# A change to a kernel

A Trainium2 kernel in raw Bass. Each change is traced through the code before it is run; then its result is given, and at the end why.

## The inputs

From the reference program:

~~~python
D_MODEL = 1024
BATCH = 1
SEQ = 256
DEPTH = 2
GRID_W = 64
CTX_LEN = 256
D_MIX = D_MODEL
F_GROUPS = 4
F_GROUP_DIM = 64
F_WIDTH = F_GROUPS * F_GROUP_DIM
MLA_HEADS = 8
QK_NOPE_DIM = 64
QK_ROPE_DIM = 32
V_HEAD_DIM = 64
MLA_WIDTH = MLA_HEADS * V_HEAD_DIM
Q_LORA_RANK = 256
KV_LORA_RANK = 128
CONV_WIDTH = D_MIX - F_WIDTH - MLA_WIDTH
CONV_KERNEL = 31
D_IN = F_WIDTH + Q_LORA_RANK + KV_LORA_RANK + QK_ROPE_DIM + 2 * CONV_WIDTH
SPLITS = (F_WIDTH,
          F_WIDTH + Q_LORA_RANK,
          F_WIDTH + Q_LORA_RANK + KV_LORA_RANK,
          F_WIDTH + Q_LORA_RANK + KV_LORA_RANK + QK_ROPE_DIM)
D_FF = 4 * D_MODEL
N_MOD = 6
ROPE_BASE = 10000.0
ROPE_AXIS_DIM = QK_ROPE_DIM // 2
ATTN_SCALE = (QK_NOPE_DIM + QK_ROPE_DIM) ** -0.5
Q_BLOCK = 128
EPS = 1e-6
DEPTH_2 = 1
N_BRANCH = 3
MIX_W = D_MODEL // 2
RWKV_HEAD = 64
RWKV_HEADS = MIX_W // RWKV_HEAD
RWKV_DECAY_RANK = 64
RWKV_A_RANK = 64
RWKV_G_RANK = 128
RWKV_GN_EPS = RWKV_HEAD * 1e-5
S5_GROUP = 16
def setup_inputs(seed=0):
    out = dict(first_inputs(seed))
    for name, value in second_inputs(seed + 1).items():
        if name != "x":
            out[name + "_2"] = value
    return out
def setup_inputs(seed=0):
    import zlib
    import numpy as np
    out = dict(_drawn_inputs(seed))
    spreads = {}
    factors = {'norm1_g': 3.886,
     'q_norm_g': 8.0,
     'kv_norm_g': 8.0,
     'b_dw': 8.0,
     'conv_ln_g': 4.95,
     'conv_ln_b': 8.0,
     'norm_mix_2': 3.165,
     'rw_w_up_2': 2.75,
     'rw_a0_2': 5.663,
     'rw_k_k_2': 64.0,
     'rw_k_a_2': 7.025,
     'rw_ln_w_2': 37.313,
     'rw_ln_b_2': 41.993,
     's5_a_re_2': 64.0,
     's5_a_im_2': 38.024,
     's5_b_re_2': 52.368,
     's5_b_im_2': 54.104,
     's5_c_re_2': 54.04,
     's5_c_im_2': 52.2,
     's5_log_step_2': 42.744,
     's5_b_glu_2': 64.0,
     'gla_norm_2': 7.646,
     'norm_mem_2': 8.0,
     'norm_xattn_2': 8.0,
     'norm_ffn_2': 17.091,
     'ffn_conv_b_2': 17.455,
     'norm_final_2': 7.968}
    for name, (base, spread) in spreads.items():
        noise = np.random.default_rng([zlib.crc32(name.encode()), seed]).standard_normal(out[name].shape)
        drawn = base * np.exp(spread * noise) if base else spread * noise
        out[name] = __import__('jax').numpy.asarray(drawn.astype(out[name].dtype))
    for name, factor in factors.items():
        out[name] = (out[name] * factor).astype(out[name].dtype)
    return out
~~~

## The kernel

This version passes the check below. Parts that the changes do not touch are left out, as marked.

~~~python
from contextlib import ExitStack
import numpy as np
import concourse.bass as bass
from concourse import mybir
F32 = mybir.dt.float32
ALU = mybir.AluOpType
ACT = mybir.ActivationFunctionType
AX = mybir.AxisListType.X
P = 128
T = 256
D = 1024
KD = D // P
LAYERS = 2
N_MOD = 6 * KD
HEADS, NOPE, ROPE, DV = 8, 64, 32, 64
DQ, DKV = 256, 128
DF = 256
DC = 256
TAPS = 31
PAD = TAPS // 2
F_COLS = 0
CQ_COLS = DF
CKV_COLS = CQ_COLS + DQ
KR_COLS = CKV_COLS + DKV
A_COLS = KR_COLS + ROPE
DFF = 4 * D
ATTN_SCALE = float(NOPE + ROPE) ** -0.5
MIX = 512
RH, RD = 8, 64
CHUNK = 64
NCH = T // CHUNK
S5G, S5C, S5N = 32, 16, 64
S5T = S5G * S5N // P
GH, GDK, GDV = 4, 64, 128
XH, XD = 4, 256
DFF2 = 2816
FT2 = DFF2 // P
RW0, S50, GLA0, GATE0 = 0, 1792, 2304, 3856
TILES_PER_CHUNK = 16
MOD_BLOCKS = N_MOD // 4
MOD_FIRST = 2 * KD // 4
CS_WIDE = 62
MOD_TURN_STEP = 13
MOD_READ_STEP = 15
MOD_STEP = {2: 0, 5: 1, 8: 2, 11: 3, 18: 4, 21: 5, 24: 6, 27: 7, 30: 8}
MOD_LATE = 9
WO_EARLY = 3
GATE_EARLY = 3
GLA_RAW = 3
X_CHUNK = 12
RW_ORDER = (12, 13, 4, 5, 6, 7, 0, 1, 2, 3, 8, 9, 10, 11)
RW_FIRST = 2
RW_BUFFERS = 4
RW_LAG = 4
EPS = 1e-6
Z_ORDER = (6, 7, 8, 9, 0, 1, 2, 3, 4, 5)
# ... lines 57 to 63 stand in the diff
BRANCH_ORDER = [(n, b) for n in range(3) for b in (1, 2)] + [(n, 0) for n in range(3)]
BRANCH_ORDER += [(n, b) for n in range(3, D // 128) for b in (1, 2, 0)]
LAG = 3
SUM_ORDER = (0, 1, 2, 3, 4, 6, 7, 8)
SUMMED = {0: 7, 1: 7, 2: 6, 3: 7, 4: 6, 6: 7, 7: 7, 8: 7}
SLOTS = 4
ROUND = 12582912.0
TWO_PI = 6.2831850
DECAY = float(np.exp(-0.5))
PAIRS1 = DFF // P // 2
PAIRS2 = KD // 2
PRODUCTS = (("a11", "b11"), ("a12", "b21"), ("s4", "b22"), ("s1", "t1"), ("s3", "t3"), ("s2", "t2"), ("a22", "t4"))
PLACE = {"p1": 0, "p2": 1, "p3": 2, "p5": 3, "p7": 4, "p6": 5, "p4": 6}
ROLES = {"a11": 0, "a12": 1, "s1": 2, "a22": 3}
SUMS = {"s2": 0, "s3": 1, "s4": 2}
def mlp_order(l):
    halves = 2 if l == 0 else 1
    per = PAIRS1 // halves
    out = []
    for hf in range(halves):
        out += [("m1", hf, p, 0, 1) for p in range(hf * per, hf * per + per)]
        out += [("m2", hf, p, g, per // 4) for p in range(PAIRS2) for g in range(per // 4)]
    return out
UP_RAW = 3
UP_SEVEN = tuple(range(UP_RAW, FT2, 2))
DOWN_PAIRS, DOWN_GROUPS = 3, 3
def ffn_order():
    out = [("up", 0, i, 0, 1) for i in UP_SEVEN]
    return out + [("dn", 0, p, g, DOWN_GROUPS) for p in range(DOWN_PAIRS) for g in range(DOWN_GROUPS)]
def down_rows(g):
    return min(4, FT2 // 2 - 4 * g)
def weight_stream():
    out = []
    def gemm(name, array, layer, rows, cols, n_tiles=None, r0=0, c0=0):
        for n in range(cols // P):
            for k in range(rows // P):
                out.append(((name, layer, n, k), array, layer, [(r0 + k * P, P, c0 + n * P, P)]))
    def z_tile(l, n, k):
        if n < 2:
            return [(k * P, P, CQ_COLS + n * P, P)]
        if n == 2:
            return [(k * P, P, CKV_COLS, P)]
        if n == 3:
            return [((4 * k + g) * P, P, KR_COLS, ROPE) for g in range(4)]
        if n < 6:
            return [(k * P, P, F_COLS + (n - 4) * P, P)]
        return [(k * P, P, A_COLS + (n - 6) * P, P)]
    def aligned():
        while len(out) % 4:
            out.append((("pad", len(out)), None, 0, []))
    def whole():
        while len(out) % TILES_PER_CHUNK:
            out.append((("pad", len(out)), None, 0, []))
    def mod(l, q, k0=0, k1=KD):
        aligned()
        for k in range(k0, k1):
            for j in range(4):
                out.append((("mod", l, q, k, j), "w_mod", l, [(k * P, P, (4 * q + j) * P, P)]))
    def keys(n0, n1):
        for n in range(n0, n1):
            for k in range(KD):
                out.append((("xk", 0, n, k), "xa_wkv_2", 0, [(k * P, P, n * P, P)]))
    def values(half):
        for k in range(KD):
            for j in range(4):
                out.append((("xv", half, j, k), "xa_wkv_2", 0, [(k * P, P, D + (4 * half + j) * P, P)]))
    mod(0, 0)
    keys(0, 2)
    mod(0, 1)
    keys(2, 6)
    mod(0, 2)
    keys(6, 8)
    values(0)
    mod(0, 3)
# ... lines 138 to 145 stand in the diff
                    for role in range(4):
                        for j in range(4):
                            k, n = j + 4 * (role % 2), item[role // 2]
                            out.append((("zq", 0, 0, p, 0, role, j), "w_in", 0, z_tile(0, n, k)))
# ... lines 150 to 158 stand in the diff
            if i == 1:
                mod(1, MOD_BLOCKS - 1, 4, KD)
        w = NOPE + ROPE
        for h in range(HEADS):
            for k in range(2):
                half = ROPE // 2
                c = h * w
                out.append((("q", l, h, k), "w_uq", l, [(k * P, P, c, w), (k * P, P, c + NOPE + half, half),
                                                       (k * P, P, c + NOPE, half)]))
        kv = NOPE + DV
        for i in range(HEADS // 2):
            out.append((("kn", l, i, 0), "w_ukv", l, [(0, P, 2 * i * kv, NOPE), (0, P, (2 * i + 1) * kv, NOPE)]))
        while len(out) % 4:
            out.append((("pad", len(out)), None, 0, []))
        for i in range(HEADS // 2):
            out.append((("v", l, i, 0), "w_ukv", l, [(0, P, 2 * i * kv + NOPE, DV), (0, P, (2 * i + 1) * kv + NOPE, DV)]))
        gemm("wf", "w_fourier", l, DF, DF)
        if l == 0:
            for q in range(MOD_LATE):
                mod(1, q)
        for n in range(WO_EARLY):
            for k in range(6):
                out.append((("wo", l, n, k), "w_o", l, [(k * P, P, n * P, P)]))
        gemm("pw2", "w_pw2", l, DC, DC)
        for n in range(KD):
            for k in range(6 if n < WO_EARLY else 0, KD):
                out.append((("wo", l, n, k), "w_o", l, [(k * P, P, n * P, P)]))
        whole()
        for i, (what, hf, p, g, n) in enumerate(mlp_order(l)):
            if l == 0 and i == 1:
                mod(1, MOD_LATE)
            for role in range(4):
                for j in range(4):
                    c = 2 * p + role // 2
                    if what == "m1":
                        r, array = j + 4 * (role % 2), "w_mlp1"
                    else:
                        r, array = 2 * (4 * (n * hf + g) + j) + role % 2, "w_mlp2"
                    out.append(((what, l, hf, p, g, role, j), array, l, [(r * P, P, c * P, P)]))
        if l == 0:
            mod(1, MOD_LATE + 1)
            mod(1, MOD_LATE + 2, 0, 4)
    def tiles(name, c0, order):
        for n in order:
            for k in range(KD):
                out.append(((name, 0, n, k), "w_in_2", 0, [(k * P, P, c0 + n * P, P)]))
    for k in range(KD // 4):
        out.append((("gkd", 0, 0, k), "w_in_2", 0, [((4 * k + g) * P, P, GLA0 + 1024, 16, 16 if g else 0) for g in range(4)]))
    tiles("glain", GLA0, (0, 1))
    for n in range(2):
        out.append((("gkup", 0, n, 0), "gla_gk_up_2", None, []))
    tiles("glain", GLA0, range(2, 8))
    tiles("s5in", S50, range(4))
    tiles("glago", GLA0 + 1024 + 16, range(4))
    tiles("rw", RW0, RW_ORDER)
    tiles("gateA", GATE0, range(GATE_EARLY))
    for n in range(4):
        out.append((("wa_up", 0, n, 0), "wa_up", None, []))
    gemm("g_up", "rw_g_up_2", 0, P, MIX)
    for n in range(GATE_EARLY, 14):
        for k in range(KD):
            out.append((("gateA", 0, n, k), "w_in_2", 0, [(k * P, P, GATE0 + n * P, P)]))
    for n in range(4):
        for k in range(4):
            out.append((("glu", 0, n, k), "s5_w_glu_2", 0, [(k * P, P, n * P, P)]))
        for k in range(KD):
            out.append((("gateB", 0, n, k), "w_in_2", 0, [(k * P, P, GATE0 + (14 + n) * P, P)]))
    gemm("gateC", "w_in_2", 0, D, 6 * P, c0=GATE0 + 18 * P)
    for n, b in BRANCH_ORDER:
        for k in range(4):
            out.append((("br", 0, n, 4 * b + k), "w_branch_2", b, [(k * P, P, n * P, P)]))
    gemm("wout", "w_out_2", 0, D, D)
    gemm("xq", "xa_wq_2", 0, D, D)
    gemm("xo", "xa_wo_2", 0, D, D)
    whole()
    for i in range(FT2):
        if i in UP_SEVEN:
            for role in range(4):
                for j in range(4):
                    r, c = j + 4 * (role % 2), (role // 2) * DFF2 + i * P
# ... lines 239 to 274 left out
NTAB_FIRST = sum(n for _, n in TABLES)
# ... lines 276 to 282 left out
def tables():
# ... lines 284 to 315 left out
    return np.concatenate([t[n] for n, _ in TABLES], 1).astype(np.float32)
def two_blocks(nc, weights, vectors, table_in, x_in, ctx_in, mem_in, c_in, s5b_in, s5c_in, out):
    stream = weight_stream()
    at = {key: i for i, (key, _, _, _) in enumerate(stream)}
    n_chunks = len(stream) // TILES_PER_CHUNK
    with ExitStack() as ctx:
# ... lines 322 to 383 left out
        quad_chunk = [at[(what, l, hf, p, g, 0, 0)] // TILES_PER_CHUNK for l, what, hf, p, g, _ in quads]
        quad_first = {(l, hf, what, p, g): n for n, (l, what, hf, p, g, _) in enumerate(quads)}
# ... lines 386 to 442 left out
        r_r, r_k, r_v, r_wg, r_lw, r_a, r_g, r_kk, _, r_e, r_at, r_kh, r_rt, r_a2, r_k2, r_bon = [page(i) for i in range(16)]
# ... lines 444 to 508 left out
                    else:
                        count[at_key] = count.get(at_key, 0) + 1
                        eng.wait_ge(s, count[at_key])
                elif key is None:
                    count[at_key] = count.get(at_key, 0) + 1
                return ins
            return did
        def side(l):
            return slice(0, 2 * T) if l == 0 else slice(T, 2 * T)
        def sides(l):
            return (0, 1) if l == 0 else (1,)
        def steps(l):
            q_tiles = range(4) if l == 0 else range(2, 4)
            return [(i, hh, qt) for i in range(HEADS // 2) for qt in q_tiles for hh in range(2)]
        def s5_turned_back(eng, n):
            eng.wait_ge(S["s5_states"], n + 1)
        def key_tiles(qt):
            return 2 if qt < 2 else 4
        kept_turns = nc.dram_tensor("kept_turns", (P, 4, 2, 4 * T), F32).ap()
        kept = nc.dram_tensor("kept_keys_values", (P, 4, 4 * T), F32).ap()
        block = ctx.enter_context(nc.Block())
        @block.tensor
        def _(pe):
            uses = [0] * 8
            turn = {"run": 0, "hold": 0, "mod": 0, "state": 0}
            pools = {"run": [0, 1, 2, 3, 4], "hold": [5, 6], "mod": [7]}
            state = {"chunk": -1, "owed": 0, "kept": None, "late": 0}
            def open_bank(key, pool="run"):
                b = pools[pool][turn[pool] % len(pools[pool])]
                turn[pool] += 1
                if uses[b]:
                    pe.wait_ge(bank_free[b], uses[b])
                uses[b] += 1
                plan[key] = (b, uses[b])
                return ps[:, b, :]
            def weight(key, wide=1):
                i = at[key]
                c, j = divmod(i, TILES_PER_CHUNK)
                if c == state["kept"] and wide == 1:
                    return ring[:, c % SLOTS, j, :]
                while state["chunk"] < c:
                    if state["chunk"] >= 0:
                        state["owed" if state["kept"] is None else "late"] += 1
                    state["chunk"] += 1
                    n = state["chunk"]
                    pe.wait_ge(landed[n % SLOTS], 16 * (n // SLOTS + 1))
                assert state["chunk"] == c
                if wide > 1:
                    assert j + wide <= TILES_PER_CHUNK
                    return ring[:, c % SLOTS, j:j + wide, :].rearrange("p a b -> p (a b)")
                return ring[:, c % SLOTS, j, :]
            def keep_chunk(key):
                weight(key)
                state["kept"] = at[key] // TILES_PER_CHUNK
            def give_back():
                state["owed"] += state["late"]
                state["kept"], state["late"] = None, 0
            def mm(o_, lhsT, rhs, start=True, stop=True, done=None):
                ins = nc.tensor.matmul(o_, lhsT, rhs, start=start, stop=stop, skip_group_check=True)
                if done is not None:
                    ins.then_inc(bank_full[plan[done][0]], 1)
                elif state["owed"]:
                    ins.then_inc(chunks_used, state["owed"])
                    state["owed"] = 0
            def gemm(name, l, n, K, rhs, o_, key, m=P, ready=None):
                for k in range(K):
                    if ready is not None:
                        ready(k)
                    w = weight((name, l, n, k))
                    mm(o_, w[:, 0:m], rhs(k), k == 0, k == K - 1, key if k == K - 1 else None)
            pe.wait_ge(S["first_loaded"], 48)
            ones = table("ones")
            def stat(key, K, src, ready, lhsT=None, open_=True, n=2 * T, c0=0):
                o_ = open_bank(key, "hold")
                for k in range(K):
                    ready(k)
                    mm(o_[:, c0:c0 + n], ones if lhsT is None else lhsT, src(k), k == 0, k == K - 1,
                       key if k == K - 1 else None)
            def mod_part(l, q):
                return (1, MOD_FIRST, MOD_BLOCKS) if q >= MOD_FIRST else (0, 0, MOD_FIRST)
            def mod_block(l, q, k0=0, k1=KD):
                part, first, end = mod_part(l, q)
                key = ("modp", l, part)
                if q == first:
                    open_bank(key, "mod")
                a = CS_WIDE - 32 - 2 * (q - first)
                for k in range(k0, k1):
                    g = k % 4
                    mm(bank(key)[32 * g:32 * g + 32, :], cs[:, k, a:a + 32], weight(("mod", l, q, k, 0), 4), q == first and k < 4,
                       q == end - 1 and k >= 4, key if q == end - 1 and k == KD - 1 else None)
            def mod_turn(l, part):
                taken(pe, ("modp", l, part))
                key = ("mod", l, part)
                o_ = open_bank(key, "mod")
                for j in range(4):
                    mm(o_[:, 32 * j:32 * j + 32], mod_rows[:, part, j * P:(j + 1) * P], table("pick")[:, 0:32], True, True,
                       key if j == 3 else None)
            def narrow(name, l, n, cols_, rhs, key, ready=None):
                for k in range(KD):
                    g = slice(32 * (k % 4), 32 * (k % 4) + 32)
                    if k % 4 == 0:
                        w = weight((name, l, n, k // 4))
                    if ready is not None:
                        ready(k)
                    mm(bank(key)[g, cols_], w[:, g], rhs(k), k < 4, k >= 4, key if k == KD - 1 else None)
            def kr_sum(l):
                taken(pe, ("z", l, 3))
                key = ("kr", l)
                o_ = open_bank(key)
                for g, c in ((2, 0), (3, ROPE // 2)):
                    mm(o_[32 * g:32 * g + 32, :], table("pick")[:, c:c + ROPE], z[:, 3, :], True, True, key if g == 3 else None)
            def norm_stat_step(key, norm, k, s, K=KD):
                n_sum = SUMMED[norm]
                if k < n_sum - 1:
                    return
                if k == n_sum - 1:
                    open_bank(key, "hold")
                    pe.wait_ge(S["square_sums"], SUM_ORDER.index(norm) + 1)
                    mm(bank(key)[:, s], ones, sq[:, 0, s], True, False)
                    return
                pe.wait_ge(S["squares"], KD * norm + (2 * k + 2 if norm == 4 else k + 1))
                mm(bank(key)[:, s], ones, sq[:, k, s], False, k == K - 1, key if k == K - 1 else None)
            open_bank(("mst", 0), "hold")
            for k in range(KD):
                pe.wait_ge(S["mem_squares"], k + 1)
                mm(bank(("mst", 0))[:, 0:T], ones, memsq[:, k, :], k == 0, k == KD - 1, ("mst", 0) if k == KD - 1 else None)
            def mem_keys(n0, n1):
                for n in range(n0, n1):
                    key = ("xk", n)
                    o_ = open_bank(key)
                    for k in range(KD):
                        pe.wait_ge(S["mem_ready"], k + 1)
                        mm(o_[:, 0:T], weight(("xk", 0, n, k)), memn[:, k, :], k == 0, k == KD - 1, key if k == KD - 1 else None)
            def mem_values(half, k0, k1):
                if k0 == 0:
                    for tt in range(2):
                        open_bank(("xv", half, tt))
                for k in range(k0, k1):
                    w = weight(("xv", half, 0, k), 4)
                    for tt in range(2):
                        mm(bank(("xv", half, tt)), memn[:, k, tt * P:(tt + 1) * P], w, k == 0, k == KD - 1,
                           ("xv", half, tt) if k == KD - 1 else None)
            pe.wait_ge(S["silu_c"], 2)
            mod_block(0, 0)
            mem_keys(0, 2)
            mod_block(0, 1)
            mem_keys(2, 6)
            mod_block(0, 2)
            mem_keys(6, 8)
            mem_values(0, 0, KD)
            for k in range(KD):
                norm_stat_step(("st", 0), 0, k, slice(0, 2 * T))
            mod_block(0, 3)
            mem_values(1, 0, 2)
            mod_turn(0, 0)
            mem_values(1, 2, KD)
            pe.wait_ge(S["tables_loaded"], 16)
            for l in range(LAYERS):
                s = side(l)
                if l == 1:
                    mod_block(1, MOD_LATE + 1)
                    mod_block(1, MOD_LATE + 2, 0, 4)
                def z_act(form, j, first):
                    if form in ("b11", "b21", "b22"):
                        return hT[:, j + (0 if form == "b11" else 4), half_b(0) if form == "b22" else half_a(0)]
                    f = ("t1", "t3", "t2", "t4").index(form)
                    if first and j == 0:
                        pe.wait_ge(S["z_forms"], f + 1)
                    return z_form[f][:, j, :]
                def z_quad(p):
                    n_quad = quad_first[0, 0, "zq", p, 0]
                    for i, (wf, af) in enumerate(PRODUCTS):
                        b, o = divmod(i * T, 512)
                        key = ("zq", 0, 0, p, b)
                        if o == 0:
                            open_bank(key)
                        for j in range(4):
                            r = z_act(af, j, n_quad == 0)
                            if wf in ROLES:
                                lhsT = weight(("zq", 0, 0, p, 0, ROLES[wf], j))
                            else:
                                lhsT = sums[:, n_quad % 2, SUMS[wf], j * P:(j + 1) * P]
                            if i == 2 and j == 0:
                                pe.wait_ge(S["quad_sums"], n_quad + 1)
                            mm(bank(key)[:, o:o + T], lhsT, r, o == 0 and j == 0, j == 3,
                               key if j == 3 and (o + T == 512 or i == 6) else None)
                def z_plain(n, first):
                    key = ("z", l, n)
                    sz = slice(0, 2 * T) if n in (2, 3) else s
                    o_ = open_bank(key)
                    def ready(k):
                        if first:
                            pe.wait_ge(S["h_ready"], KD * l + k + 1)
                        if n == 2 and l == 1:
                            pe.wait_ge(S["h_ctx_ready"], k + 1)
                    if n == 3:
                        narrow("z", l, n, sz, lambda k: hT[:, k, sz], key)
                    else:
                        gemm("z", l, n, KD, lambda k: hT[:, k, sz], o_[:, sz], key, ready=ready)
                def latent_sums():
                    pe.wait_ge(S["lora_squares"], 3 * l + 3)
                    o_ = open_bank(("stq", l), "hold")
                    for k in range(2):
                        mm(o_[:, s], ones, sq[:, k, s], k == 0, k == 1, ("stq", l) if k == 1 else None)
# ... lines 713 to 729 stand in the diff
                    if i == 2:
                        mod_block(1, MOD_LATE + 2, 4, KD)
                    if i == 4:
                        mod_turn(1, 1)
                    z_plain(n, i == 0)
                    if n == 4:
                        kr_sum(l)
                    if n == 3:
                        latent_sums()
                token_tiles = range(4) if l == 0 else range(2, 4)
                for tt in token_tiles:
                    key = ("ab", l, tt)
                    o_ = open_bank(key)
                    for c in range(2):
                        taken(pe, ("z", l, 4 + c) if l else ("zq", 0, 0, 2, 3))
                        mm(o_[:, c * 2 * P:(c + 1) * 2 * P], z[:, 4 + c, tt * P:(tt + 1) * P], table("dft"), True, True,
                           key if c == 1 else None)
                pe.wait_ge(S["cq_ready"], 2 * l + 2)
                for h in range(HEADS):
                    key = ("q", l, h)
                    o_ = open_bank(key)
                    gemm("q", l, h, 2, lambda k: z[:, k, s], o_[:, s], key)
                pe.wait_ge(S["ckv_ready"], l + 1)
                for i in range(HEADS // 2):
                    key = ("kn", l, i)
                    o_ = open_bank(key)
                    gemm("kn", l, i, 1, lambda k: z[:, 2, :], o_[:, :], key)
                for tt in range(4):
                    key = ("v", l, tt)
                    o_ = open_bank(key)
                    mm(o_[:, :], z[:, 2, tt * P:(tt + 1) * P], weight(("v", l, 0, 0), 4), True, True, key)
                def fy(c, l=l):
                    key = ("fy", l, c)
                    o_ = open_bank(key)
                    for sd in sides(l):
                        for j in range(2):
                            tt = 2 * sd + j
                            taken(pe, ("ab", l, tt))
                            for part, tb in ((0, "cn"), (1, "sn")):
                                last = sd == 1 and j == 1 and part == 1
                                mm(o_[:, sd * T:(sd + 1) * T], ab[:, tt, (2 * c + part) * P:(2 * c + part + 1) * P],
                                   table(tb)[:, j * T:(j + 1) * T], j == 0 and part == 0, j == 1 and part == 1,
                                   key if last else None)
                def wf(n, l=l):
                    key = ("wf", l, n)
                    o_ = open_bank(key)
                    gemm("wf", l, n, 2, lambda k: fyT[:, k, side(l)], o_[:, side(l)], key, ready=lambda k: taken(pe, ("fy", l, k)))
                if l == 0:
                    for c in range(2):
                        fy(c)
                    for n in range(2):
                        wf(n)
                todo = steps(l)
                pe.wait_ge(S["kr_spread"], l + 1)
                for j in range(len(todo) + LAG + 2):
                    if j < len(todo):
                        i, hh, qt = todo[j]
                        h = 2 * i + hh
                        taken(pe, ("q", l, h))
                        taken(pe, ("kn", l, i))
                        key = ("s", l, j)
                        o_ = open_bank(key)
                        mm(o_[:, 0:key_tiles(qt) * P], qT[0:96, h, qt * P:(qt + 1) * P], kT[0:96, h, 0:key_tiles(qt) * P],
                           True, True, key)
                    if l == 0 and j in MOD_STEP:
                        mod_block(1, MOD_STEP[j])
                    if l == 1 and j in FY_STEP:
                        fy(FY_STEP.index(j))
                    if 0 <= j - LAG < len(todo):
                        t = j - LAG
                        qt = todo[t][2]
                        key = ("t", l, t)
                        o_ = open_bank(key)
                        pe.wait_ge(S["prob_ready"], len(steps(0)) * l + t + 1)
                        for kt in range(key_tiles(qt)):
                            ins = nc.tensor.transpose(o_[:, kt * P:(kt + 1) * P], prob[:, t % 4, kt * P:(kt + 1) * P],
                                                      table("ident"))
                        ins.then_inc(bank_full[plan[key][0]], 1)
                    if l == 1 and j in WF_STEP:
                        wf(WF_STEP.index(j))
# ... lines 810 to 812 left out
                    if t >= 0 and t % 2 == 1:
                        i, _, qt = todo[t]
# ... lines 815 to 854 left out
                for n in range(KD + 2):
# ... lines 856 to 865 left out
                    if l == 0 and n >= KD:
                        mod_block(1, MOD_LATE, 4 * (n - KD), 4 * (n - KD) + 4)
                per = PAIRS1 // (2 if l == 0 else 1)
                def h_act(form, j, first, l=l):
                    if form == "b11":
                        if first:
                            pe.wait_ge(S["h_half"], (16 if l else 0) + j + 1)
                        return hT[:, j, half_a(l)]
                    if form in ("b21", "b22"):
                        if first:
# ... lines 876 to 878 left out
                    if first and j == 0:
                        pe.wait_ge(S["h_forms"], 4 * l + f + 1)
                    return h_form_tile(l, f, j)
                def hid_act(form, kp, hf, first, l=l):
                    w = width(l)
                    done = PAIRS1 * l + per * hf + kp + 1
                    if form in ("b11", "b21", "b22"):
                        if first and form == "b11":
# ... lines 887 to 889 left out
                    if first and form == "t1":
# ... lines 891 to 894 left out
                for what, hf, p, g, groups in mlp_order(l):
# ... lines 896 to 899 left out
                    for i, (wf, af) in enumerate(PRODUCTS):
# ... lines 901 to 926 left out
            def gate_tiles(count):
                for _ in range(count):
# ... lines 929 to 950 left out
            for part in range(2):
                key = ("sbt", part)
                o_ = open_bank(key)
                for g in range(4):
                    ins = nc.tensor.transpose(o_[:, g * P:(g + 1) * P],
                                              s5bb[:, part, 4 * g:4 * g + 4, :].rearrange("p n c -> p (n c)"), table("ident"))
# ... lines 957 to 967 left out
            def blocks(key, lhs, rhs, tiles):
                o_ = open_bank(key)
                for n, i in enumerate(tiles):
# ... lines 971 to 978 left out
            blocks(("gatt",), g_ki, g_qd, (0, 1))
            blocks(("gket",), g_ke, None, (0, 1))
# ... lines 981 to 993 left out
            for part in range(2):
                taken(pe, ("sbt", part))
            def s5_in(m):
# ... lines 997 to 999 left out
                for part in range(2):
                    for n in (2 * m, 2 * m + 1):
                        g, j = divmod(n, 4)
                        jp = slice(32 * j, 32 * j + 32)
                        mm(bank(("bu", n))[:, part * T:(part + 1) * T], s5bt[jp, part, g, :], s5u[jp, g, :], True, True,
                           ("bu", n) if part else None)
            def s5_out(m):
# ... lines 1007 to 1011 left out
                for part in range(2):
                    for n in (2 * m, 2 * m + 1):
                        j = n % 4
                        mm(bank(key)[32 * j:32 * j + 32, 0:T], s5c[:, part, n, :], s_s[n % 4][:, part, :], part == 0, part == 1,
                           key if j == 3 and part else None)
# ... lines 1017 to 1026 left out
            for i in range(2):
                for c in range(NCH):
                    cc = slice(c * CHUNK, (c + 1) * CHUNK)
                    for part in range(2 if c else 1):
                        for hh in range(2):
# ... lines 1032 to 1034 left out
                            lhsT, rhs = (g_s[hp, i, c, :], g_qd[hp, i, cc]) if part else (g_vt[hp, i, c, :], g_att[hp, i, cc])
                            mm(oo, lhsT, rhs, part == 0, part == 1 or c == 0, key if i == 1 and c == NCH - 1 and part else None)
# ... lines 1037 to 1082 left out
            for half in range(2):
                blocks(("vt", half), r_v, None, (2 * half, 2 * half + 1))
            gate_tiles(2)
            pe.wait_ge(S["rw_dve"], 5)
            def product(name, lhs, rhs, needs=()):
                for half in range(2):
                    for nd in needs:
                        taken(pe, (nd, half))
                    blocks((name, half), lhs, rhs, (2 * half, 2 * half + 1))
# ... lines 1092 to 1251 left out
            def seven(what, p, g, groups, rows, rhs):
                n_quad = quad_first[LAYERS, 0, what, p, g]
                for i, (wf, af) in enumerate(PRODUCTS):
# ... lines 1255 to 1302 left out
        def _(act):
# ... lines 1304 to 1340 left out
            def mod_rows_out(l, part):
                key = ("modp", l, part)
                finished(act, key)
                did(f(mod_rows[:, part, :], bank(key), ACT.Copy), key=key, wait=False)
# ... lines 1345 to 1368 left out
            for l in range(LAYERS):
# ... lines 1370 to 1396 left out
                if l == 0:
                    for item, _ in Z_FIRST:
                        if not isinstance(item, tuple):
                            z_out(item)
                            if item == 3:
                                latent_roots()
                            continue
                        p = item[0] // 2
                        first_product(0, "zq", 0, p)
                        taken(act, ("zq", 0, 0, p, 3))
                        for n in item:
# ... lines 1408 to 1412 left out
                for i, n in enumerate(Z_ORDER if l else ()):
# ... lines 1414 to 1446 left out
                for j in range(len(todo) + LAG):
# ... lines 1448 to 1454 left out
                    if l == 0 and MOD_STEP.get(j) == MOD_FIRST - 1:
# ... lines 1456 to 1564 left out
            for part in range(2):
                copied(("sbt", part), s5bt[:, part, :, :].rearrange("p g m -> p (g m)"), n=512)
# ... lines 1567 to 1573 left out
            def gates_(count):
                for _ in range(count):
# ... lines 1576 to 1713 left out
        def _(pool):
# ... lines 1715 to 1795 left out
        def _(dve):
# ... lines 1797 to 1799 left out
            def mods(l, part, n0, n1):
                key = ("mod", l, part)
# ... lines 1802 to 1865 left out
            def s5_inputs(part):
# ... lines 1867 to 1871 left out
                if part == 0:
# ... lines 1873 to 1876 left out
                elif part == 1:
# ... lines 1878 to 1949 left out
            mods(0, 0, 0, 4 * MOD_FIRST)
            for l in range(LAYERS):
# ... lines 1952 to 1993 left out
                for n, (tap, k) in enumerate(rest[:TAPS_EARLY[l]]):
# ... lines 1995 to 2021 left out
                mods(l, 1, 4 * MOD_FIRST, N_MOD)
# ... lines 2023 to 2035 left out
                for j in range(len(todo) + 1):
# ... lines 2037 to 2049 left out
                    if l == 0 and j == MOD_READ_STEP:
                        mods(1, 0, 0, 4 * MOD_FIRST)
# ... lines 2052 to 2083 left out
                first = quad_first[l, 0, "m1", 0, 0]
                end = first + len(mlp_order(l))
                for n, (what, hf, p, g, groups) in enumerate(mlp_order(l), first):
# ... lines 2087 to 2090 left out
                    if l == 0 and n == first + 1:
                        s5_turn_rate()
                    if l == 0 and n == first + 4:
# ... lines 2094 to 2098 left out
                    if l == 1 and n == first:
# ... lines 2100 to 2193 left out
            for n in range(S5T):
# ... lines 2195 to 2208 left out
                for part in range(2):
                    did(v.tensor_tensor_scan(s_w[n % 2][:, part, :], mag, bu[:, part, :], 0.0, ALU.mult, ALU.add),
                        "s5_scanned", wait=part == 1)
# ... lines 2212 to 2414 left out
        def _(sp):
# ... lines 2416 to 2507 left out
~~~

## The check

Each version is built for the chip and then run in the instruction-level simulator with its race detector on. The run must end, and the outputs must be finite and agree with the reference within bounds. A version can fail by a data race, a semaphore race, a deadlock, NaN or inf, wrong values, a read of memory that it has not written, or a refusal by the build. The simulator fills memory that was never written with NaN and refuses most reads of bytes that still belong to an earlier tile.

## Change 1, to the kernel above

~~~diff
--- before.py
+++ after.py
@@ -57,7 +57,7 @@
 TAPS_EARLY = (24, 34)
 TAPS_MIDDLE = (16, 16)
 TAPS_PARTS = (6, 20)
-Z_FIRST = ((6, 1), (7, 1), ((8, 9), 1), (2, 1), ((0, 1), 2), (3, 1), ((4, 5), 1))
+Z_FIRST = ((6, 2), (7, 3), ((8, 9), 3), (2, 2), ((0, 1), 3), (3, 0), ((4, 5), 3))
 Z_SEVEN = (4, 0, 2)
 FY_STEP = (1, 2)
 WF_STEP = (3, 4)
@@ -138,8 +138,8 @@
     values(1)
     for l in range(LAYERS):
         if l == 0:
-            q = MOD_FIRST
-            for item, blocks in Z_FIRST:
+            part = 2 * MOD_FIRST
+            for item, halves in Z_FIRST:
                 if isinstance(item, tuple):
                     whole()
                     p = item[0] // 2
@@ -150,9 +150,9 @@
                 else:
                     for k in range(KD if item != 3 else KD // 4):
                         out.append((("z", 0, item, k), "w_in", 0, z_tile(0, item, k)))
-                for _ in range(blocks):
-                    mod(0, q)
-                    q += 1
+                for _ in range(halves):
+                    mod(0, part // 2, 4 * (part % 2), 4 * (part % 2) + 4)
+                    part += 1
         for i, n in enumerate(Z_ORDER if l else ()):
             for k in range(KD if n != 3 else KD // 4):
                 out.append((("z", l, n, k), "w_in", l, z_tile(l, n, k)))
@@ -713,17 +713,17 @@
                     o_ = open_bank(("stkv", l), "hold")
                     mm(o_[:, :], ones, sq[:, 2, :], True, True, ("stkv", l))
                 if l == 0:
-                    q = MOD_FIRST
-                    for i, (item, n_blocks) in enumerate(Z_FIRST):
+                    part = 2 * MOD_FIRST
+                    for i, (item, halves) in enumerate(Z_FIRST):
                         if isinstance(item, tuple):
                             z_quad(item[0] // 2)
                         else:
                             z_plain(item, i == 0)
                         if item == 3:
                             latent_sums()
-                        for _ in range(n_blocks):
-                            mod_block(0, q)
-                            q += 1
+                        for _ in range(halves):
+                            mod_block(0, part // 2, 4 * (part % 2), 4 * (part % 2) + 4)
+                            part += 1
                     kr_sum(0)
                     mod_turn(0, 1)
                 for i, n in enumerate(Z_ORDER if l else ()):
~~~

### Trace

1. The hunks, in the diff's order.
- Constants: `Z_FIRST` changes from block counts (1,1,1,1,2,1,1) to half-block counts (2,3,3,2,3,0,3).
- `weight_stream`: after each item it now emits `mod(0, part // 2, 4 * (part % 2), ...)`, 16 tiles per call instead of 32. This touches tile positions, `ring` slots and chunk numbers.
- PE block: the same split is made in the `mod_block` calls. This touches PSUM bank 7 (pool "mod"), `cs`, `bank_full[7]` and `bank_free[7]`.

2. Do the halves cover every block? The new sum is 2+3+3+2+3+0+3 = 16. `part` starts at 2·MOD_FIRST. MOD_FIRST = 2·8//4 = 4, so `part` runs 8..23 and q runs 4..11, with k 0..3 and then 4..7 for each. MOD_BLOCKS = 48//4 = 12, so the last call is q = 11, k = 4..7. Coverage is complete with no overlap.

3. Does the stream stay aligned, and does its length change? Before the z section there are 32+16+32+32+32+16+32+32+32 = 256 tiles, a multiple of 16. Counting from there:
- Item 6 gives 8 tiles, two halves bring it to 40, item 7 to 48, three halves to 96. `whole()` adds nothing.
- The quad (8,9) brings it to 112 and three halves to 160.
- Item 2 gives 168 and two halves give 200. `whole()` gives 208.
- The quad (0,1) gives 224 and three halves give 272.
- Item 3 adds 2 tiles, giving 274, with no halves. `whole()` gives 288.
- The quad (4,5) gives 304 and three halves give 352.

The old stream is 8+32+8+32 = 80, 96, 128, 136, 168, 176, 192, 256, 258, aligned 260, 292, `whole()` 304, 320, 352. Both end at 352, so later chunk numbers are unchanged.

4. Can a wide read cross a chunk? The halves start at 8, 24, 48, 64, 80, 112 and so on, all multiples of 4. Each `weight(("mod", l, q, k, 0), 4)` therefore starts at j = 0, 4, 8 or 12, and `assert j + wide <= TILES_PER_CHUNK` holds. PE visits the keys in stream order, so `assert state["chunk"] == c` also holds. The quads fill chunks starting at 96, 208 and 288, each one whole chunk. `quad_chunk` is computed from `at`, so it follows the move. The lines that load the ring are left out.

5. Accumulation flags with a split block: the start flag is `q == first and k < 4`. For q = 4 the first half starts each of the four 32-partition groups once, and the second half adds. Stop and `done` fire only at q = 11, in the second half, with the increment at k = 7. By themselves these flags survive the split.

6. Which bank does the split block use? The opening lines are:
`if q == first:` / `open_bank(key, "mod")`.
This test does not look at `k0`. Do earlier half-block calls ever have q equal to `first`? The earlier half calls are `mod_block(1, MOD_LATE + 2, 0, 4)`, its partner, and `mod_block(1, MOD_LATE, 4 * (n - KD), ...)`, with q = 11 and 9, while `mod_part` gives first = 4 for them. They open nothing. The new code calls q = 4 in halves: part 8 gives `mod_block(0, 4, 0, 4)` and part 9 gives `mod_block(0, 4, 4, 8)`. Both satisfy q == first, so `open_bank(("modp", 0, 1), "mod")` runs twice.

7. Counting bank 7 by hand, since `pools["mod"]` is `[7]` alone:
- `mod_block(0, 0)` opens it and `uses[7]` becomes 1, for ("modp",0,0).
- `mod_turn(0, 0)` waits `bank_free[7]` >= 1 and `uses[7]` becomes 2, for ("mod",0,0).
- Part 8 waits `bank_free[7]` >= 2, `uses[7]` becomes 3, and `plan` gets (7, 3). Four matmuls are issued with no `done`.
- Part 9 finds `uses[7]` = 3 and emits `pe.wait_ge(bank_free[7], 3)`. Then `uses[7]` becomes 4 and `plan` becomes (7, 4).

8. Who could raise `bank_free[7]` to 3? It would have to be a reader of the third use. That use has key ("modp",0,1), read by `mod_rows_out`: `finished(act, key)` followed by `did(f(mod_rows[:, part, :], bank(key), ACT.Copy), key=key, wait=False)`. The body of `finished` is left out, but it must await the fill of that bank. The only increment for this key is `ins.then_inc(bank_full[plan[done][0]], 1)` on the matmul of q = 11, k = 7. PE issues that matmul after the wait of part 9. `bank_full[7]` stands at 2 there, from ("modp",0,0) and ("mod",0,0), and the planned count for the reader is now 4. Even the old count of 3 would not be reached.

9. Could another reader release the bank first? The earlier uses account for the two releases that `mod_turn(0, 0)` and part 8 rely on: the ACT copy of ("modp",0,0) and the vector reads of ("mod",0,0). Bank 7 is in no other printed pool before this point, and layer 1's openings come later on PE. PE takes its stream in order, so it cannot step past the wait. ACT needs PE's later matmul, and PE needs ACT's release. That is a closed cycle, independent of timing.

10. Remaining places: `latent_sums()` still follows item 3, and `kr_sum(0)` with `mod_turn(0, 1)` still follows the last half. With zero halves after item 3, `range(0)` emits nothing on either side, so stream and PE agree. The hold and run banks open in the same order as before. Nothing here fails earlier than part 9.

11. Weighing: stream length, alignment and coverage all hold. The fault is the second `open_bank` at q = 4. It puts a wait for `bank_free[7]` >= 3 in front of the very matmuls whose completion would allow that release. It is met right after the first z item, on every schedule. Values and races are not reached, since PE stops there. The forecast is a deadlock.

Verdict before the run: it deadlocks (chance of passing: 3 in 100).

### Result

The version deadlocked.

~~~text
DeadlockException: Deadlock detected!
simulate(): machine quiescent with 47 timeline(s) still parked — deadlock:
  core 0 I-14144: parked on SemWait { wait: SyncWait { sync_type: semaphore, id: 120, ant_name: Some("chunks_used"), wait_mode: sem_ge_reg, wait_value: None, wait_reg: Some("SP_tmp_14093") }, receive_overhead_ns: 0 }
  core 0 I-321: parked on SemWait { wait: SyncWait { sync_type: semaphore, id: 115, ant_name: Some("bank7_free"), wait_mode: sem_ge_imm, wait_value: Some(3), wait_reg: None }, receive_overhead_ns: 29 }
  core 0 I-7425: parked on SemWait { wait: SyncWait { sync_type: semaphore, id: 103, ant_name: Some("bank3_full"), wait_mode: sem_ge_imm, wait_value: Some(3), wait_reg: None }, receive_overhead_ns: 8 }
[cut]
~~~

## Trying a fix

Steps 6 and 7 found this fault: `bank7_free` with wait value 3 in the message is part 9's wait, set off by the new half-block calls. A repair must open the bank only for the half with `k0 == 0`; no other printed opening repeats this slip.

~~~diff
--- before.py
+++ after.py
@@ -590,5 +590,5 @@
                 part, first, end = mod_part(l, q)
                 key = ("modp", l, part)
-                if q == first:
+                if q == first and k0 == 0:
                     open_bank(key, "mod")
                 a = CS_WIDE - 32 - 2 * (q - first)
~~~

Part 8 now opens bank 7 as its third use, and part 9 adds to that use without a wait. The start flags already cover only k below 4, and the one increment at q = 11, k = 7 raises `bank_full[7]` to the planned 3. Whole-block calls have `k0` at 0 and are unaffected. What remains is the left-out ring loading code, which could depend on the moved quad chunks; the printed arithmetic favours a pass. Chance of passing: 88 in 100.

The patched version passed the check.

The pass bears out that the second opening of bank 7 for `("modp", 0, 1)` made the wait cycle, which is gone; the patched version was not run on a chip. The patch cures the fault, adds no order and keeps all of change 1. The forecast's "without a wait" is too wide: part 9 needs no bank wait, but `weight` still waits on `landed` for its next chunk. The forecast's doubt about ring loading concerned left-out lines; the run met no fault there.

## Why change 1 failed

A wait may not stand, on the same engine, in front of the instruction whose completion its release depends on. This follows from the kernel's code. Before the change, each part's first block was one call, so `if q == first:` was true once; the half calls already there had q = 9 and 11. A chip would hang too (not run): the Trainium skill's page "Debugging Trainium Hangs" lists unsatisfiable semaphore waits as a cause.

The trace in hindsight. The forecast was right, and by the true cause. Step 6 decided it, by seeing that `if q == first:` does not look at `k0`; step 7 counted the wait value that the message prints. Both hold. Step 8 rested on the left-out body of `finished`, and step 9 on the partly left-out reader of ("mod", 0, 0). The message bears out the earlier releases, since the parked wait is likely PE's and stands past the waits for 1 and 2. The patched version's pass also bears out steps 3 and 4 on the stream's order and alignment, and step 5 on the flags of the split block.

To carry over. When a loop body that opens a PSUM bank on its first block is split into partial calls, check that the opening test is true for the first of the partial calls and for no other, and count the waits on a pool of one bank.
